# A change to a kernel

A Trainium2 kernel in raw Bass. Each change is traced through the code before it is run; then its result is given, and at the end why.

## The inputs

From the reference program:

~~~python
D_MODEL = 1024
BATCH = 1
SEQ = 512
DEPTH = 1
SB_HEADS = 16
SB_HEAD_DIM = 64
SB_WIDTH = SB_HEADS * SB_HEAD_DIM
RET_HEADS = 4
RET_QK_DIM = 256
RET_V_DIM = 2 * RET_QK_DIM
RET_QK_WIDTH = RET_HEADS * RET_QK_DIM
RET_V_WIDTH = RET_HEADS * RET_V_DIM
N_BRANCH = 2
BLOCK = 128
D_FF = -(-8 * D_MODEL // (3 * 256)) * 256
ROPE_BASE = 10000.0
EPS = 1e-6
N_MOD = 6
IN_SPLITS = (SB_WIDTH, 2 * SB_WIDTH, 3 * SB_WIDTH,
             3 * SB_WIDTH + RET_QK_WIDTH,
             3 * SB_WIDTH + 2 * RET_QK_WIDTH,
             3 * SB_WIDTH + 2 * RET_QK_WIDTH + RET_V_WIDTH,
             3 * SB_WIDTH + 2 * RET_QK_WIDTH + 2 * RET_V_WIDTH)
IN_WIDTH = 3 * SB_WIDTH + 2 * RET_QK_WIDTH + 2 * RET_V_WIDTH + N_BRANCH * D_MODEL
MEM_LEN = 256
MIX_WIDTH = D_MODEL
GDN_HEADS = 4
GDN_HEAD_DIM = 128
GDN_WIDTH = GDN_HEADS * GDN_HEAD_DIM
CFM_WIDTH = MIX_WIDTH - GDN_WIDTH
GDN_SHORT_CONV = 4
CHUNK = 64
CFM_KERNEL = 31
XATTN_HEADS = 4
D_FF_2 = 2816
FFN_CONV = 3
def setup_inputs(seed=0):
    out = dict(first_inputs(seed))
    for name, value in second_inputs(seed + 1).items():
        if name != "x":
            out[name + "_2"] = value
    return out
def setup_inputs(seed=0):
    import zlib
    import numpy as np
    out = dict(_drawn_inputs(seed))
    spreads = {}
    factors = {'g_norm1': 3.233,
     'b_branch': 8.0,
     'g_norm2': 3.221,
     'cfm_ln_b_2': 4.643,
     'ffn_conv_b_2': 3.966,
     'cfm_dw_b_2': 2.728}
    for name, (base, spread) in spreads.items():
        noise = np.random.default_rng([zlib.crc32(name.encode()), seed]).standard_normal(out[name].shape)
        drawn = base * np.exp(spread * noise) if base else spread * noise
        out[name] = jnp.asarray(drawn.astype(out[name].dtype))
    for name, factor in factors.items():
        out[name] = (out[name] * factor).astype(out[name].dtype)
    return out
~~~

## The kernel

This version passes the check below. Parts that the changes do not touch are left out, as marked.

~~~python
from contextlib import ExitStack, contextmanager
import numpy as np
import concourse.bass as bass
from concourse import mybir
F32 = mybir.dt.float32
F32R = mybir.dt.float32r
BF16 = mybir.dt.bfloat16
ALU = mybir.AluOpType
ACT = mybir.ActivationFunctionType
AX = mybir.AxisListType
P = 128
D = 1024
KT = D // P
T = 512
# ... lines 15 to 18 left out
AHEAD = RING - 1
# ... lines 20 to 24 left out
D_FF = 2816
FT = D_FF // P
# ... lines 27 to 32 left out
CONV_F = 3
# ... lines 34 to 44 left out
class At:
    def __init__(self, c, i=None, m=0):
        self.c, self.i, self.m = c, i, m
    def __add__(self, k):
        return At(self.c + k, self.i, self.m)
    def val(self):
        return self.c if self.i is None else self.i * self.m + self.c
    def slot(self, n):
        assert self.m % n == 0
        return self.c % n
    def div(self, n):
        assert self.m % n == 0
        return At(self.c // n, self.i, self.m // n)
# ... lines 58 to 60 left out
    def own(self, ins):
        ins.then_inc(self.sem, 1)
        self.at = self.at + 1
        self.eng.wait_ge(self.sem, self.at.val())
    def next(self, n=1):
        self.at = self.at + n
        self.eng.wait_ge(self.sem, self.at.val())
# ... lines 68 to 70 left out
def loop(eng, n, counts):
    start = [c.at.c for c, _ in counts]
    with eng.Fori(0, n) as i:
        for (c, per), s in zip(counts, start):
            c.at = At(s, i, per)
        yield i
        for (c, per), s in zip(counts, start):
            assert c.at.c == s + per, (str(c.sem), c.at.c - s, per)
    for (c, per), s in zip(counts, start):
        c.at = At(s + n * per)
PHASES = [
    ("sb_v", 8), ("sb_qk", 24), ("sb_out", 8), ("ret", 64), ("merge", 8), ("out", 8),
    ("ff_in", 44), ("ff_out", 24),
    ("gdn_in", 28), ("mix_out", 8), ("kv", 16), ("xq", 8), ("xo", 8), ("up", 44), ("down", 24),
# ... lines 85 to 91 stand in the diff
LEVELS = 7
COLS = [
    ("c", 8), ("b_ada", 48), ("g_norm1", 8), ("b_branch", 16), ("g_norm2", 8), ("g_final", 8),
    ("norm_g", 48), ("mem_g", 8), ("gdn_conv", 3 * GDN_H * CONV_G), ("cfm_conv", CFM_T * CONV_C), ("cfm_b", CFM_T),
    ("ln_g", CFM_T), ("ln_b", CFM_T), ("gdn_g", 1), ("a_log", 1), ("dt_bias", 1),
    ("ff_conv", 2 * FT * CONV_F), ("ff_conv_b", 2 * FT),
# ... lines 98 to 104 left out
U0, N_UNITS = starts(PHASES)
T0, _ = starts(TILES)
C0, N_COLS = starts(COLS)
# ... lines 108 to 129 left out
def build_program(nc, dram):
    ctx = ExitStack()
    with ctx:
# ... lines 133 to 148 left out
        x_hi = fixed("x_hi", (P, KT, T), F32R)
        x_lo = fixed("x_lo", (P, KT, T), F32R)
        cols = fixed("cols", (P, N_COLS))
# ... lines 152 to 171 left out
        tn = fixed("tn", (P, 2, T))
# ... lines 173 to 180 left out
        gate_t = tn
# ... lines 182 to 207 left out
        (ht, h_hi, h_lo), _ = overlay(
            over, ("ht", (P, 2, T), F32), ("h_hi", (P, FT, T), F32R), ("h_lo", (P, FT, T), F32R))
# ... lines 210 to 223 left out
        def product(m):
            return [sqacc[:], sqt[:], tn[:, 0, :], tn[:, 1, :], late[:, 0, :], late[:, 1, :], late[:, 2, :],
# ... lines 226 to 237 left out
        ht2 = sqt
        (g_hi, g_lo), _ = overlay(over, ("g_hi", (P, FT, T), F32R), ("g_lo", (P, FT, T), F32R))
        (yv2,), _ = overlay(x_at, ("yv2", (P, KT, T), F32))
        acc = ctx.enter_context(nc.psum_tensor("acc", [P, 2 * T], F32))
        aux = ctx.enter_context(nc.psum_tensor("aux", [P, 6 * T], F32))
        rs = aux[:, 5 * T:6 * T]
        def bank(t):
# ... lines 245 to 251 stand in the diff
        hi_ready, lo_ready, unit_used = sem("hi_ready"), sem("lo_ready"), sem("unit_used")
        acc_free = [sem("acc_free0"), sem("acc_free1")]
        S = {n: sem(n) for n in (
            "dve_step", "act_step", "pool_step",
            "decay_free", "decay_loaded", "consts_loaded", "x_loaded", "tables_loaded", "consts_ready", "stored",
            "ada0_loaded0", "ada0_loaded1", "ada0_loaded2", "ada0_loaded3", "ada1_loaded", "ada_used",
# ... lines 258 to 264 left out
            "resid_ready", "hidden_f", "hidden_hi", "hidden",
            "xg_ready", "xc_ready", "on_hi", "mem_loaded", "nega_ready", "ab_ready", "gb_ready", "gb_turned", "gbt_ready", "gc_done", "egc_ready", "gc_seen",
            "logits_ready", "scaled", "tap_made", "conv_ready", "kvq_ready", "gsq_ready", "gstat_done", "groot_ready", "k_normed", "q_normed",
            "cfin_ready", "gc_row", "egr_ready", "gc_masked", "dec_ready", "beta_row", "kb_ready",
            "kk_done", "xt_ready", "x_turned", "x_first", "kv_turned", "kv_token", "zz_done", "zs_ready",
            "xz_done", "x_upd", "x_new", "qk_done", "at_ready", "wt_done", "nwt_ready", "vnew_done", "vnew_ready", "o_done",
            "o_ready", "s_done", "s_ready", "qe_ready", "cf_pool", "cf_dve", "cfsum_done", "cfc_ready", "cfsq_ready",
# ... lines 272 to 278 stand in the diff
        block = ctx.enter_context(nc.Block())
        @block.sync
        def _(sp_):
            def load(u):
                s = u.slot(RING)
                if u.i is not None or u.c >= RING:
                    sp_.wait_ge(lo_ready, (u + (1 - RING)).val())
                if u.i is None:
                    src = dram["weights"][u.c]
                else:
                    src = dram["weights"][bass.ds(u.val(), 1), :, :].rearrange("a p n -> (a p) n")
                sp_.dma_start(raw[s][:], src).then_inc(raw_loaded[s], 16)
            sp_.dma_start(cols[:], dram["cols"]).then_inc(S["consts_loaded"], 16)
# ... lines 292 to 301 left out
            def load_units(first, end):
                with sp_.Fori(0, (end - first) // 4) as i:
# ... lines 304 to 309 left out
            with sp_.Fori(0, RET_H) as i:
                for j in range(16):
                    if 6 <= j < 14:
                        n = At(2 * KT + j - 6, i, 8)
                        sp_.wait_ge(S["ada_used"], n.val())
                        sp_.dma_start(ada1[:], dram["ada"][bass.ds(n.val(), 1), :, :]
                                      .rearrange("a p n -> (a p) n")).then_inc(S["ada1_loaded"], 16)
                    load(At(U0["ret"] + j, i, 16))
                    if j == 3:
                        sp_.wait_ge(S["decay_free"], i + 1)
                        sp_.dma_start(decay[:], dram["tables"][:, bass.ds(i * T + 2 * T, T)]
# ... lines 321 to 331 left out
        def _(pool):
            step = Count(pool, S["pool_step"])
            rsq, used = Count(pool, S["rsq_ready"]), Count(pool, S["rsq_used"])
            def add_square(k):
                rsq.next()
                if k:
                    used.own(nc.gpsimd.tensor_tensor(sqacc[:], sqacc[:], tn[:, k % 2, :], ALU.add))
                if k == KT - 1:
                    pool.sem_inc(S["sq_ready"], 1)
# ... lines 341 to 344 left out
            def split_lo(u):
                s = u.slot(RING)
                pool.wait_ge(hi_ready, (u + 1).val())
                nc.gpsimd.tensor_tensor(w_lo[s][:], raw[s][:], w_hi[s][:].bitcast(F32),
                                        ALU.subtract).then_inc(lo_ready, 1)
            def split_units(first, end):
                with pool.Fori(0, (end - first) // RING) as i:
# ... lines 352 to 372 left out
            pool.sem_inc(S["cf_pool"], 1)
# ... lines 374 to 381 left out
            split_units(U0["kv"] + RING, U0["up"])
            split_units(U0["up"], NU)
        @block.scalar
        def _(act):
# ... lines 386 to 389 left out
            def split_hi(u):
                if u.i is None and u.c >= NU:
                    return
                s = u.slot(RING)
                act.wait_ge(raw_loaded[s], (u.div(RING).val() + 1) * 16)
                if u.i is not None or u.c >= RING:
                    act.wait_ge(unit_used, (u + (1 - RING)).val())
                f(w_hi[s][:], raw[s][:]).then_inc(hi_ready, 1)
# ... lines 398 to 403 left out
            def norm_hi(shift):
                for k in range(KT):
                    own["normed"].next()
                    own["norm_hi"].own(f(x_hi[:, k, :], tn[:, k % 2, :], ACT.Identity,
                                         bias=mod[:, shift * KT + k:shift * KT + k + 1]))
            def square_tile(k):
                if k >= 3:
                    own["rsq_used"].next()
                own["rsq_ready"].own(f(tn[:, k % 2, :] if k else sqacc[:], resid[:, k, :], ACT.Square))
            def scaled_tile(k, gain):
                own["res_ready"].next()
                own["norm_hi"].own(f(x_hi[:, k, :], resid[:, k, :], scale=gain[:, k:k + 1]))
# ... lines 416 to 431 left out
            for half in range(2):
                for j in range(4):
                    split_hi(At(4 * half + j + AHEAD))
                act.wait_ge(unit_used, 4 * half + 4)
# ... lines 436 to 440 left out
            def qk_tile(u, t, dst, scale):
                split_hi(u + AHEAD)
                act.wait_ge(unit_used, (u + 1).val())
# ... lines 444 to 446 left out
            def pair(p):
# ... lines 448 to 478 left out
                act.wait_ge(unit_used, (u + 1).val())
                step.own(f(gates[:, p, :], bank(t), ACT.Identity, bias=cols[:, C0["b_branch"] + p:C0["b_branch"] + p + 1]))
                nc.scalar.sem_inc(acc_free[t.slot(2)], 1)
# ... lines 482 to 489 left out
            with loop(act, RET_H, [(own["rv_ready"], 4), (own["tile_done"], 8), (own["oraw_ready"], 4),
# ... lines 491 to 495 left out
                act.wait_ge(unit_used, (u0 + 8).val())
                for b in range(NB):
                    own["rv_ready"].own(f(rv[:, b, :], aux[:, (2 + b) * T:(3 + b) * T]))
                def gate(e):
                    split_hi(u0 + 8 + e + AHEAD)
                    act.wait_ge(unit_used, (u0 + 8 + e + 1).val())
                    own["gate_ready"].own(f(gate_t[:, e % 2, :], bank(At(e)), ACT.Silu))
                    nc.scalar.sem_inc(acc_free[e % 2], 1)
# ... lines 504 to 508 left out
                for e in range(RET_VT):
                    own["tile_done"].next()
                    own["oraw_ready"].own(f(oraw[:, e, :], bank(At(e))))
                    nc.scalar.sem_inc(acc_free[e % 2], 1)
# ... lines 513 to 522 left out
            with loop(act, 2, [(own["gate_ready"], 4), (own["merged_f"], 4), (own["merged_hi"], 4)]) as i:
                for n in range(4):
                    u = At(U0["merge"] + n, i, 4)
                    split_hi(u + AHEAD)
                    act.wait_ge(unit_used, (u + 1).val())
                    own["gate_ready"].own(f(gate_t[:, n % 2, :], bank(At(n)), ACT.Sigmoid,
                                            bias=cols[:, bass.ds(i * 4 + (C0["b_branch"] + KT + n), 1)]))
                    nc.scalar.sem_inc(acc_free[n % 2], 1)
# ... lines 531 to 538 left out
            with loop(act, FT // 2, [(own["gate_ready"], 2), (own["hidden_f"], 2), (own["hidden_hi"], 2)]) as i:
                for n in range(2):
                    u, t = At(U0["ff_in"] + 2 * n, i, 4), At(2 * n)
                    split_hi(u + AHEAD)
                    act.wait_ge(unit_used, (u + 1).val())
                    own["gate_ready"].own(f(gate_t[:, n, :], bank(t), ACT.Silu))
                    nc.scalar.sem_inc(acc_free[t.slot(2)], 1)
# ... lines 546 to 566 left out
            def free(t):
                nc.scalar.sem_inc(acc_free[t.slot(2)], 1)
# ... lines 569 to 645 left out
            for c in range(NB):
                own["x_turned"].next()
                act.wait_ge(unit_used, U0["gdn_in"] + 28)
# ... lines 649 to 678 left out
            def output_hi(c):
                own["on_ready"].next()
                own["on_hi"].own(f(chunk(x_hi, c), chunk(vf, c)))
# ... lines 682 to 699 left out
            roots(bank(At(T0["mix_out"] + 1)), 1.0 / (CFM_T * P), bank(At(T0["mix_out"] + 1)), own["rs_ready"])
# ... lines 701 to 703 left out
            for k in range(CFM_T):
                own["cfn_ready"].next()
                step.own(f(cfy[:, k, :], cfy[:, k, :], ACT.Silu, bias=cols[:, C0["ln_b"] + k:C0["ln_b"] + k + 1]))
                own["norm_hi"].own(f(x_hi[:, GDN_H + k, :], cfy[:, k, :]))
# ... lines 708 to 723 left out
            for n in range(KT):
                u, t = At(U0["kv"] + n), At(T0["kv"] + n)
                split_hi(u + AHEAD)
                act.wait_ge(unit_used, (u + 1).val())
                own["km_ready"].own(f(kmt[:, n, :], bank(t)[:, 0:MEM]))
                free(t)
                if n:
                    scaled_tile(n - 1, norm_g[2])
            for half in range(2):
# ... lines 733 to 738 left out
                act.wait_ge(unit_used, U0["kv"] + 12 + 4 * half)
# ... lines 740 to 749 left out
            def turned(h):
                own["px_turned"].next()
                own["pxt_ready"].own(f(pxt[:, h % 2, :], aux[:, 4 * T:6 * T]))
            def values_hi(h):
                for d in range(2):
                    own["tile_done"].next()
                    own["xo_hi_ready"].own(f(xo_hi[:, 2 * h + d, :], bank(At(T0["xq"] + V_AT[2 * h + d]))))
# ... lines 757 to 778 left out
            split_hi(At(U0["up"] + AHEAD))
            root(1.0 / D)
            for k in range(KT):
                own["res_ready"].next()
                own["norm_hi"].own(f(x_hi[:, k, :], resid[:, k, :], scale=norm_g[4][:, k:k + 1]))
                own["rsq_ready"].own(f(yv_o[:, k, :], resid[:, k, :], ACT.Square))
            split_hi(At(U0["up"] + 4))
            split_hi(At(U0["up"] + 5))
            root(1.0 / D)
            split_hi(At(U0["up"] + 6))
            split_hi(At(U0["up"] + 7))
            def first_tap(m, src, n):
                own["scaled"].next()
                w = cols[:, bass.ds(n * CONV_F + (C0["ff_conv"] + CONV_F - 1), 1)]
                b = cols[:, bass.ds(n + C0["ff_conv_b"], 1)]
                own["conv0_ready"].own(f(tn[:, m, :], src, ACT.Identity, scale=w, bias=b))
            def gate_half():
                own["conv2_ready"].next()
                own["silu2_ready"].own(f(tn[:, 0, :], tn[:, 0, :], ACT.Silu))
            def hidden_half(n):
                own["conv2_ready"].next()
                own["hidden_f"].next()
# ... lines 801 to 826 stand in the diff
        def _(dve):
            own = {n: Count(dve, S[n]) for n in S}
            step = own["dve_step"]
            V = nc.vector
            def col(name, k):
                return cols[:, bass.ds(k + C0[name], 1)]
            def free(t):
                V.sem_inc(acc_free[t.slot(2)], 1)
            def at_tile(buf, k):
                return buf[:, bass.ds(k, 1), :].rearrange("p a n -> p (a n)")
# ... lines 837 to 839 left out
            def evict(dst, t, end=None):
                (end or step).own(V.tensor_tensor(dst, bank(t), rs_sb, ALU.mult))
                free(t)
# ... lines 843 to 869 left out
            step.own(V.tensor_tensor(mod[:, 0:2 * KT], aux[:, 4 * T:4 * T + 2 * KT],
                                     cols[:, C0["b_ada"]:C0["b_ada"] + 2 * KT], ALU.add))
            step.own(V.scalar_tensor_tensor(gain1[:], mod[:, KT:2 * KT], 1.0,
                                            cols[:, C0["g_norm1"]:C0["g_norm1"] + KT], ALU.add, ALU.mult))
            def norm(gain, shift):
                own["rs_ready"].next()
                def low(k):
                    own["norm_hi"].next()
                    own["x_ready"].own(V.scalar_tensor_tensor(x_lo[:, k, :], tn[:, k % 2, :], shift[:, k:k + 1],
                                                              x_hi[:, k, :].bitcast(F32), ALU.add, ALU.subtract))
                for k in range(KT):
                    own["normed"].own(V.scalar_tensor_tensor(tn[:, k % 2, :], resid[:, k, :], gain[:, k:k + 1], rs,
# ... lines 882 to 887 left out
            def pair_values(p):
                own["vp_ready"].own(V.tensor_copy(vp, v_sb[:, :, bass.ds(p * P, P)]))
            def out_lo(t, p):
                own["osb_hi_ready"].next()
                own["osb_ready"].own(V.tensor_tensor(at_tile(osb_lo, p), bank(t), at_tile(osb_hi, p).bitcast(F32),
                                                     ALU.subtract))
                free(t)
            def qk_low(t, hi, lo, scale):
                own["qk_hi_ready"].next()
                own["qk_ready"].own(V.scalar_tensor_tensor(lo[:], bank(t), scale, hi[:].bitcast(F32), ALU.mult, ALU.subtract))
                free(t)
            def pair(p):
# ... lines 900 to 908 left out
                def low(h):
                    own["sp_hi_ready"].next()
                    own["sp_split"].own(V.tensor_tensor(sp_lo[h][:], sp[h][:], sp_hi[h][:].bitcast(F32), ALU.subtract))
# ... lines 912 to 931 left out
            for n in range(PAIRS):
                t = At(32 + n)
                own["gate_ready"].next()
                dve.wait_ge(unit_used, U0["sb_out"] + n + 1)
                own["msb_ready"].own(V.tensor_tensor(msb[:, n, :], bank(t), gates[:, n, :], ALU.mult))
                free(t)
# ... lines 938 to 943 left out
            def rotate(u, dst):
                a, b = bank(At(0)), bank(At(1))
                dve.wait_ge(unit_used, (u + 1).val())
                step.own(V.tensor_tensor(dst[:, 0, :], a, cos, ALU.mult))
                step.own(V.tensor_tensor(dst[:, 1, :], a, sin, ALU.mult))
                free(At(0))
                dve.wait_ge(unit_used, (u + 2).val())
                step.own(V.tensor_tensor(sqt[:], b, sin, ALU.mult))
                step.own(V.tensor_tensor(dst[:, 0, :], dst[:, 0, :], sqt[:], ALU.subtract))
                step.own(V.tensor_tensor(sqt[:], b, cos, ALU.mult))
                free(At(1))
                own["qk_rot"].own(V.tensor_tensor(dst[:, 1, :], dst[:, 1, :], sqt[:], ALU.add))
            def square(src, first, last):
                end = own["sq_ready"] if last else step
                if first:
                    end.own(V.tensor_tensor(sqacc[:], src, src, ALU.mult))
                else:
                    step.own(V.tensor_tensor(sqt[:], src, src, ALU.mult))
# ... lines 962 to 965 left out
            with loop(dve, RET_H, [(own["recip_ready"], 1), (own["rs_ready"], 1), (step, 10 + 3 + 6 + 1 + 1 + 16), (own["qk_rot"], 2), (own["ada_used"], 8), (own["ada1_loaded"], 16 * KT),
# ... lines 967 to 981 left out
                V.sem_inc(S["decay_free"], 1)
# ... lines 983 to 999 left out
                for n in range(KT):
                    if n % 2 == 0:
                        own["tile_done"].next()
                    else:
                        dve.wait_ge(unit_used, (u0 + 12 + n // 2 + 1).val())
# ... lines 1005 to 1025 left out
            with loop(dve, 2, [(step, 12)]) as i:
                for n in range(4):
                    dve.wait_ge(unit_used, At(U0["out"] + n + 1, i, 4).val())
                    residual(At(n), i * 4 + n, 2)
            V.sem_inc(S["sq_ready"], 1)
# ... lines 1031 to 1033 left out
            with loop(dve, FT // 2, [(own["gate_ready"], 2), (own["hidden_f"], 2), (own["hidden_hi"], 2),
                                     (own["hidden"], 2)]) as i:
                for n in range(2):
                    u, t = At(U0["ff_in"] + 2 * n + 1, i, 4), At(2 * n + 1)
                    own["gate_ready"].next()
                    dve.wait_ge(unit_used, (u + 1).val())
# ... lines 1040 to 1042 left out
                    own["hidden"].own(V.tensor_tensor(at_tile(h_lo, i * 2 + n), ht[:, n, :],
                                                      at_tile(h_hi, i * 2 + n).bitcast(F32), ALU.subtract))
# ... lines 1045 to 1049 left out
            for n in range(KT):
# ... lines 1051 to 1053 left out
                else:
                    dve.wait_ge(unit_used, U0["ff_out"] + 12 * (n // 4 + 1))
# ... lines 1056 to 1084 left out
            def next_residual(y, gain, x_gain):
# ... lines 1086 to 1106 left out
                V.sem_inc(S["sq_ready"], 1)
# ... lines 1108 to 1110 left out
            def up_residual():
# ... lines 1112 to 1130 left out
                V.sem_inc(S["sq_ready"], 1)
# ... lines 1132 to 1140 left out
            dve.wait_ge(unit_used, U0["gdn_in"] + 1)
# ... lines 1142 to 1156 left out
            def cfm_tile(n):
                t = t0 + CFM + 2 * n
                dve.wait_ge(unit_used, U0["gdn_in"] + CFM + 2 * n + 1)
# ... lines 1160 to 1172 left out
                dve.wait_ge(unit_used, U0["gdn_in"] + CFM + 2 * n + 2)
# ... lines 1174 to 1217 left out
            def conv_tile(k):
                t, y = t0 + KVQ + k, qkvf[:, k, :]
                dve.wait_ge(unit_used, U0["gdn_in"] + KVQ + k + 1)
                own["scaled"].own(V.tensor_tensor(bank(t), bank(t), rs_sb, ALU.mult))
# ... lines 1222 to 1256 left out
            def gate_tile(n):
                dve.wait_ge(unit_used, U0["gdn_in"] + GATE + n + 1 if n < GDN_H - 1 else U0["gdn_in"] + 28)
# ... lines 1259 to 1284 left out
            for n in range(n_solve):
# ... lines 1286 to 1295 left out
                else:
                    own["x_upd"].own(V.tensor_tensor(xt[c], xt[c], aux[:, (4 + b) * T:(5 + b) * T], ALU.subtract))
# ... lines 1298 to 1318 left out
            def output_low(c):
                own["on_hi"].next()
                own["xg_ready"].own(V.tensor_tensor(chunk(x_lo, c), chunk(vf, c), chunk(x_hi, c).bitcast(F32), ALU.subtract))
# ... lines 1322 to 1331 left out
            for k in range(CFM_T):
                own["cfc_ready"].own(V.scalar_tensor_tensor(cfy[:, k, :], bank(At(T0["mix_out"])), -1.0 / (CFM_T * P),
# ... lines 1334 to 1340 left out
            for k in range(CFM_T):
                own["cfn_ready"].own(V.scalar_tensor_tensor(cfy[:, k, :], cfy[:, k, :], param("ln_g", k),
                                                            bank(At(T0["mix_out"] + 1)), ALU.mult, ALU.mult))
                if k == 0:
                    gated_output(2)
            for k in range(CFM_T):
                own["norm_hi"].next()
                own["xc_ready"].own(V.tensor_tensor(x_lo[:, GDN_H + k, :], cfy[:, k, :], x_hi[:, GDN_H + k, :].bitcast(F32),
                                                    ALU.subtract))
# ... lines 1350 to 1353 left out
            def sublayer_tile(t, dst):
                step.own(V.tensor_copy(dst, bank(t)))
                free(t)
                step.own(V.tensor_tensor(sqt[:], dst, dst, ALU.mult))
                step.own(V.tensor_tensor(sqacc[:], sqacc[:], sqt[:], ALU.add))
            def end_squares():
                V.sem_inc(S["sq_ready"], 1)
# ... lines 1361 to 1365 left out
            for n in range(KT):
                dve.wait_ge(unit_used, U0["mix_out"] + n + 1)
# ... lines 1368 to 1371 left out
                else:
                    sublayer_tile(At(T0["mix_out"] + (n if n < 2 else n - 2)), yv[:, n, :])
# ... lines 1374 to 1379 left out
                elif n == 5:
                    own["mem_hi_ready"].next()
                    own["mem_ready"].own(V.tensor_tensor(mem_lo[:], memf[:], mem_hi[:].bitcast(F32), ALU.subtract))
# ... lines 1383 to 1385 left out
            def queries(n):
                dve.wait_ge(unit_used, U0["xq"] + n + 1)
                evict(qx[:, n, :], At(T0["xq"] + Q_AT[n]), own["qx_ready"])
# ... lines 1389 to 1401 left out
            def out_low(h):
                for d in range(2):
                    t, k = At(T0["xq"] + V_AT[2 * h + d]), 2 * h + d
                    own["xo_hi_ready"].next()
                    own["xo_ready"].own(V.tensor_tensor(xo_lo[:, k, :], bank(t), xo_hi[:, k, :].bitcast(F32), ALU.subtract))
                    free(t)
# ... lines 1408 to 1428 left out
            for n in range(KT):
                dve.wait_ge(unit_used, U0["xo"] + n + 1)
                if n < 4:
                    step.own(V.tensor_copy(yv_o[:, n, :], aux[:, n * T:(n + 1) * T]))
                    sublayer_sums(yv_o[:, n, :])
                else:
                    sublayer_tile(At(T0["xo"] + n - 4), yv_o[:, n, :])
# ... lines 1436 to 1470 stand in the diff
                    if n < 3:
                        own["tile_done"].next()
                    else:
                        dve.wait_ge(unit_used, At(U0["down"] + 12, i, 12).val())
                    sublayer_tile(At(T0["down"] + n, i, 4), at_tile(yv2, i * 4 + n))
            end_squares()
# ... lines 1477 to 1482 left out
        def _(pe):
# ... lines 1484 to 1487 left out
            def wait_bank(t):
                if t.i is not None or t.c >= 2:
                    pe.wait_ge(acc_free[t.slot(2)], t.div(2).val())
            def weights(u):
                pe.wait_ge(lo_ready, (u + 1).val())
                return w_hi[u.slot(RING)], w_lo[u.slot(RING)]
            def three(out, a_hi, a_lo, b_hi, b_lo, first, last):
                M(out, a_hi, b_hi, start=first, stop=False)
                M(out, a_hi, b_lo, start=False, stop=False)
                return M(out, a_lo, b_hi, start=False, stop=last)
            def wt(w, k):
                return w[:, k * P:(k + 1) * P]
            def pair_tiles(u, t, hi, lo, ready):
                wait_bank(t)
                wait_bank(t + 1)
                w = [weights(u), weights(u + 1)]
                for k in range(KT):
                    ready.next()
                    for j, (wh, wl) in enumerate(w):
                        m = three(bank(t + j), wt(wh, k), wt(wl, k), hi[:, k, :], lo[:, k, :], k == 0, k == KT - 1)
                        if k == KT - 1:
                            m.then_inc(unit_used, 1)
# ... lines 1510 to 1516 left out
            def tile(u, t, hi, lo, width=T, extra=0):
                wait_bank(t)
                wh, wl = weights(u)
                for k in range(KT):
                    if extra and k == KT - 1:
                        weights(u + extra)
                    m = three(bank(t)[:, 0:width], wt(wh, k), wt(wl, k), hi[:, k, :], lo[:, k, :], k == 0, k == KT - 1)
                m.then_inc(unit_used, 1 + extra)
            def token_tiles(u, banks, hi=x_hi, lo=x_lo, ready=None):
                for j in range(4):
                    wh, wl = weights(u + j)
                    for kk in range(2):
# ... lines 1529 to 1531 left out
                        for b, bk in enumerate(banks):
                            m = three(aux[:, bk * T:(bk + 1) * T],
                                      hi[:, k, b * P:(b + 1) * P], lo[:, k, b * P:(b + 1) * P],
                                      wh[:, kk * T:(kk + 1) * T], wl[:, kk * T:(kk + 1) * T], k == 0, k == KT - 1)
                    m.then_inc(unit_used, 1)
            def column_sums(at_, sources, blocks=NB):
                for k, src in enumerate(sources):
                    for b in range(blocks):
                        m = M(aux[:, at_ + b:at_ + b + 1], src[:, b * P:(b + 1) * P], ones[:, 0:1],
# ... lines 1541 to 1557 left out
            def modulation(src, m=0):
                for n in range(KT):
                    at_ = 4 * T + m * KT + n
                    ins = M(aux[:, at_:at_ + 1], src[:, n * P:(n + 1) * P], ones[:, 0:1], start=True, stop=True)
# ... lines 1562 to 1572 left out
            tile(At(8), At(0), x_hi, x_lo)
            tile(At(9), At(1), x_hi, x_lo)
# ... lines 1575 to 1607 left out
            def gate_half(u, t, first):
                if first:
                    wait_bank(t)
                wh, wl = weights(u)
                for k in range(0, KT // 2) if first else range(KT // 2, KT):
                    m = three(bank(t), wt(wh, k), wt(wl, k), x_hi[:, k, :], x_lo[:, k, :], k == 0, k == KT - 1)
                if not first:
                    m.then_inc(unit_used, 1)
# ... lines 1616 to 1645 left out
            with loop(pe, RET_H, [(own["qk_rot"], 2), (own["rv_ready"], 4), (own["rsc_ready"], 1), (own["sq_ready"], 1), (own["recip_ready"], 1),
# ... lines 1647 to 1676 left out
                def project(n, e):
                    wh, wl = weights(u0 + 12 + n // 2)
                    at_, t = (n % 2) * RET_VT + e, t0 + 12 + n
                    m = three(bank(t), wt(wh, at_), wt(wl, at_), orh[:, e, :], orl[:, e, :], e == 0, e == RET_VT - 1)
                    if e == RET_VT - 1:
                        m.then_inc(unit_used if n % 2 else S["tile_done"], 1)
# ... lines 1683 to 1702 left out
            def down(phase, t0, hi, lo):
# ... lines 1704 to 1706 left out
                with pe.Fori(0, 2) as i:
                    for n in range(4):
                        t = At(t0 + n, i, 4)
                        wait_bank(t)
                        for k in range(FT):
                            if n == 0 and k >= FT - 2:
                                pe.wait_ge(S["hidden"], (done + (k + 3 - FT)).val())
                            at_ = n * FT + k
                            u = At(U0[phase] + at_ // KT, i, 12)
                            if at_ % KT == 0 or k == 0:
                                wh, wl = weights(u)
                            m = three(bank(t), wt(wh, at_ % KT), wt(wl, at_ % KT), hi[:, k, :], lo[:, k, :],
                                      k == 0, k == FT - 1)
                            if at_ == 4 * FT - 1:
                                weights(u + 1)
                                m.then_inc(unit_used, 2)
                            elif at_ % KT == KT - 1:
                                m.then_inc(unit_used, 1)
# ... lines 1725 to 1739 left out
            wh, wl = weights(g0)
# ... lines 1741 to 1745 left out
            m.then_inc(unit_used, 1)
# ... lines 1747 to 1861 left out
            early = n_solve - NB
# ... lines 1863 to 1877 left out
            for n in range(n_solve):
                if n < 2:
                    own["x_first"].next()
                elif n >= NB:
                    pe.wait_ge(S["x_upd"], n - NB + 1 if n <= early + 2 else n - 2)
# ... lines 1883 to 1887 left out
                if n:
                    if n - 1 >= NB:
                        pe.wait_ge(S["x_new"], n - NB if n - 1 < early else min(n - 2, early))
# ... lines 1891 to 1962 left out
            mix_w = [weights(mix_u + n) for n in range(4)]
            def gated(n, first, end, last):
                out, (wh, wl) = mix_banks[n][:, first:end], mix_w[n]
                for k in range(GDN_H):
                    M(out, wt(wh, k), x_hi[:, k, first:end], start=n != 1 and first == 0 and k == 0, stop=False,
                      skip_group_check=True)
                    M(out, wt(wh, k), x_lo[:, k, first:end], start=False, stop=False, skip_group_check=True)
                    m = M(out, wt(wl, k), x_hi[:, k, first:end], start=False, stop=last and k == GDN_H - 1,
                          skip_group_check=True)
                return m
            def channels(n, k):
                out, (wh, wl) = mix_banks[n], mix_w[n]
                M(out, wt(wh, k), x_hi[:, k, :], start=n == 1 and k == GDN_H, stop=False, skip_group_check=True)
                M(out, wt(wh, k), x_lo[:, k, :], start=False, stop=False, skip_group_check=True)
                M(out, wt(wl, k), x_hi[:, k, :], start=False, stop=False, skip_group_check=True)
# ... lines 1978 to 1993 left out
            for n in range(4):
                gated(n, 0 if n == 1 else half, T, True).then_inc(unit_used, 1)
                if n == 0:
                    memory_sums()
            for n in range(4, 8):
                tile(mix_u + n, mix_t + (n - 2), x_hi, x_lo)
            stat()
            own["mem_ready"].next()
            for n in range(KT):
                tile(At(U0["kv"] + n), At(T0["kv"] + n), mem_hi, mem_lo, width=MEM)
# ... lines 2004 to 2010 left out
            def queries(n):
                tile(At(U0["xq"] + n), At(T0["xq"] + Q_AT[n]), x_hi, x_lo)
# ... lines 2013 to 2022 left out
            def turn_probabilities(h):
                own["pxn_ready"].next()
                if h:
                    pe.wait_ge(S["pxt_ready"], h)
# ... lines 2027 to 2031 left out
            def value(h):
                own["pxt_ready"].next()
                for d in range(2):
                    t, k = At(T0["xq"] + V_AT[2 * h + d]), 2 * h + d
# ... lines 2036 to 2040 left out
            def project(n, first, end):
                wh, wl = weights(At(U0["xo"] + n))
                for k in range(first, end):
                    m = three(aux[:, n * T:(n + 1) * T], wt(wh, k), wt(wl, k), xo_hi[:, k, :], xo_lo[:, k, :],
                              k == 0, k == KT - 1)
                if end == KT:
                    m.then_inc(unit_used, 1)
# ... lines 2048 to 2065 left out
            own["xo_ready"].next(4)
# ... lines 2067 to 2073 left out
            own["xo_ready"].next(2)
            project(0, 4, 6)
            project(1, 4, 6)
            own["xo_ready"].next(2)
# ... lines 2078 to 2081 left out
            for n in range(4, KT):
                tile(At(U0["xo"] + n), At(T0["xo"] + n - 4), xo_hi, xo_lo)
            stat_spread()
            def up_part(n, first, end):
                wh, wl = weights(At(U0["up"] + n))
                for k in range(first, end):
                    m = three(up_bank(n), wt(wh, k), wt(wl, k), x_hi[:, k, :], x_lo[:, k, :], k == 0, k == KT - 1)
                if end == KT:
                    m.then_inc(unit_used, 1)
            wait_bank(At(T0["up"]))
            wait_bank(At(T0["up"] + 1))
            for k in range(KT):
                own["x_ready"].next()
                for n in range(4):
                    up_part(n, k, k + 1)
            stat()
            up_part(4, 0, KT // 2)
# ... lines 2099 to 2109 stand in the diff
    k, n = w.shape
    return w.reshape(k // P, P, n // P, P).transpose(2, 1, 0, 3).reshape(n // P, P, k)
def token_units(w):
    k, n = w.shape
    return w.reshape(k // (2 * P), 2, P, n // T, T).transpose(3, 0, 2, 1, 4).reshape(-1, P, UNIT)
def zeros(n):
    return np.zeros((n, P, UNIT), np.float32)
# ... lines 2117 to 2121 left out
def down_units(w):
    f = w.reshape(FT, P, KT, P).transpose(2, 0, 1, 3).reshape(2, 4 * FT // KT, KT, P, P).transpose(0, 1, 3, 2, 4)
    f = f.reshape(2, 4 * FT // KT, P, UNIT)
# ... lines 2125 to 2139 left out
def halves_in_turn(v):
    return np.moveaxis(v.reshape(v.shape[:-1] + (2, FT, P)), -3, -2).reshape(v.shape)
def columns(v):
    return v.reshape(-1, P).T
def weight_stream(i):
# ... lines 2145 to 2156 left out
    return {
# ... lines 2158 to 2170 left out
        "up": interleave(feature_units(i["ffn_w_up_2"][0][:, :D_FF]), feature_units(i["ffn_w_up_2"][0][:, D_FF:])),
        "down": down_units(i["ffn_w_down_2"][0]),
    }
def parameter_columns(i):
    return {
# ... lines 2176 to 2183 left out
        "ff_conv": tap_columns(halves_in_turn(i["ffn_conv_w_2"][0])),
        "ff_conv_b": columns(halves_in_turn(i["ffn_conv_b_2"][0])),
    }
def laid_out(i):
# ... lines 2188 to 2193 left out
    arrays = {
        "weights": np.concatenate([stream[n] for n, _ in PHASES]), "ada": ada,
        "cols": np.concatenate([params[n] for n, _ in COLS], 1), "small": small, "tables": tables, "x": x,
# ... lines 2197 to 2199 left out
def kernel(**inputs):
# ... lines 2201 to 2204 left out
    dram = {n: nc.dram_tensor(f"in_{n}", a.shape, mybir.dt.from_np(a.dtype), kind="ExternalInput").ap()
            for n, a in arrays.items()}
    dram["out"] = nc.dram_tensor("out", (P, KT, T), F32, kind="ExternalOutput").ap()
# ... lines 2208 to 2211 left out
~~~

## The check

Each version is built for the chip and then run in the instruction-level simulator with its race detector on. The run must end, and the outputs must be finite and agree with the reference within bounds. A version can fail by a data race, a semaphore race, a deadlock, NaN or inf, wrong values, a read of memory that it has not written, or a refusal by the build. The simulator fills memory that was never written with NaN and refuses most reads of bytes that still belong to an earlier tile.

## Change 1, to the kernel above

~~~diff
--- before.py
+++ after.py
@@ -85,7 +85,7 @@
 ]
 TILES = [
     ("first", 188), ("gdn_in", 25), ("mix_out", 6), ("kv", 8), ("xq", 8), ("x_val", 8), ("xo", 4),
-    ("up", 40), ("down", 8),
+    ("up", 22), ("down", 8),
 ]
 AB, CFM, KVQ, GATE = 0, 1, 9, 21
 Q_AT, V_AT = (0, 1, 2, 3, 4, 5, 8, 9), (6, 7, 10, 11, 12, 13, 14, 15)
@@ -245,7 +245,8 @@
             b = t.slot(2)
             return acc[:, b * T:(b + 1) * T]
         def up_bank(n):
-            return aux[:, (n - 2) * T:(n - 1) * T] if 2 <= n < 6 else bank(At(T0["up"] + (n if n < 2 else n - 4)))
+            j = n if n < 6 else (n - 6) % 4
+            return aux[:, (j - 2) * T:(j - 1) * T] if j >= 2 else acc[:, j * T:(j + 1) * T]
         def sem(name):
             return ctx.enter_context(nc.semaphore(name))
         raw_loaded = [sem(f"raw_loaded{s}") for s in range(RING)]
@@ -272,7 +273,7 @@
             "cfn_ready", "osq_ready", "ostat_done", "on_ready",
             "memsq_ready", "memstat_done", "memroot_ready", "memn_ready", "mem_hi_ready", "mem_ready",
             "km_ready", "vm_ready", "qx_ready", "xs_done", "xmax_ready", "px_ready", "pxn_ready", "px_turned",
-            "pxt_ready", "xo_hi_ready", "xo_ready", "conv0_ready", "conv2_ready", "silu2_ready",
+            "pxt_ready", "xo_hi_ready", "xo_ready", "conv0_ready", "up_free", "conv2_ready", "silu2_ready",
         )}
         NU = N_UNITS
         SC = SB_DIM ** -0.5
@@ -801,26 +802,26 @@
                 own["hidden_hi"].own(f(at_tile(g_hi, n), ht2[:]))
             def at_tile(buf, k):
                 return buf[:, bass.ds(k, 1), :].rearrange("p a n -> p (a n)")
+            early = {1: (8, 9), 2: (10, None), 3: (11, None)}
             for n in range(4):
-                if 2 * n + AHEAD >= 8:
-                    split_hi(At(U0["up"] + 2 * n + AHEAD))
+                a, b = early.get(n, (None, None))
+                if a:
+                    split_hi(At(U0["up"] + a))
                 first_tap(0, up_bank(2 * n), 2 * n)
+                if b:
+                    split_hi(At(U0["up"] + b))
+                first_tap(1, up_bank(2 * n + 1), 2 * n + 1)
                 gate_half()
-                if 2 * n + 1 + AHEAD >= 8:
-                    split_hi(At(U0["up"] + 2 * n + 1 + AHEAD))
-                first_tap(1, up_bank(2 * n + 1), 2 * n + 1)
                 hidden_half(n)
             with loop(act, FT // 2 - 2, [(own["scaled"], 4), (own["conv0_ready"], 4), (own["conv2_ready"], 4),
                                          (own["silu2_ready"], 2), (own["hidden_f"], 2), (own["hidden_hi"], 2)]) as i:
-                u, t = At(U0["up"] + 8, i, 4), At(T0["up"] + 4, i, 4)
                 for n in range(2):
-                    split_hi(u + 2 * n + AHEAD)
-                    first_tap(0, bank(t + 2 * n), i * 4 + (8 + 2 * n))
+                    for m in range(2):
+                        split_hi(At(U0["up"] + 12 + 2 * n + m, i, 4))
+                        first_tap(m, up_bank(8 + 2 * n + m), i * 4 + (8 + 2 * n + m))
                     gate_half()
-                    split_hi(u + 2 * n + 1 + AHEAD)
-                    first_tap(1, bank(t + 2 * n + 1), i * 4 + (9 + 2 * n))
                     hidden_half(i * 2 + (4 + n))
-            for u in range(U0["down"], U0["down"] + 24):
+            for u in range(U0["down"] + 1, U0["down"] + 24):
                 split_hi(At(u + AHEAD))
             root(1.0 / D)
         @block.vector
@@ -1436,35 +1437,46 @@
             end_squares()
             invert()
             up_residual()
-            def up_taps(m, src, u, n):
+            def up_scaled(n, u):
                 dve.wait_ge(unit_used, (u + 1).val())
+                src = up_bank(n)
                 own["scaled"].own(V.tensor_tensor(src, src, rs_sb, ALU.mult))
+            def up_taps(n, c):
+                m, src = n % 2, up_bank(n)
                 own["conv0_ready"].next()
                 for d in range(1, CONV_F):
-                    w, y = cols[:, bass.ds(n * CONV_F + (C0["ff_conv"] + CONV_F - 1 - d), 1)], tn[:, m, d:]
+                    w, y = cols[:, bass.ds(c * CONV_F + (C0["ff_conv"] + CONV_F - 1 - d), 1)], tn[:, m, d:]
                     ins = V.scalar_tensor_tensor(y, src[:, 0:T - d], w, y, ALU.mult, ALU.add)
                     (step if d < CONV_F - 1 else own["conv2_ready"]).own(ins)
-            def up_hidden(n):
+                j = n if n < 6 else (n - 6) % 4
+                if j < 2:
+                    V.sem_inc(acc_free[j], 1)
+                elif j < 4:
+                    V.sem_inc(S["up_free"], 1)
+            def up_block(n, u, c, ahead=True):
+                up_scaled(2 * n + 1, u + 1)
+                up_taps(2 * n, c)
+                up_taps(2 * n + 1, c + 1)
                 own["silu2_ready"].next()
                 own["hidden_f"].own(V.tensor_tensor(ht2[:], tn[:, 0, :], tn[:, 1, :], ALU.mult))
+                if ahead:
+                    up_scaled(2 * n + 2, u + 2)
+            def up_low(k):
                 own["hidden_hi"].next()
-                own["hidden"].own(V.tensor_tensor(at_tile(g_lo, n), ht2[:], at_tile(g_hi, n).bitcast(F32), ALU.subtract))
+                own["hidden"].own(V.tensor_tensor(at_tile(g_lo, k), ht2[:], at_tile(g_hi, k).bitcast(F32), ALU.subtract))
+            up_scaled(0, At(U0["up"]))
             for n in range(4):
-                for m in range(2):
-                    u = 2 * n + m
-                    up_taps(m, up_bank(u), At(U0["up"] + u), u)
-                    if u < 2 or u >= 6:
-                        free(At(T0["up"] + (u if u < 2 else u - 4)))
-                up_hidden(n)
-            with loop(dve, FT // 2 - 2, [(step, 4), (own["scaled"], 4), (own["conv0_ready"], 4), (own["conv2_ready"], 4),
+                up_block(n, At(U0["up"] + 2 * n), 2 * n)
+                up_low(n)
+            with loop(dve, FT // 2 - 3, [(step, 4), (own["scaled"], 4), (own["conv0_ready"], 4), (own["conv2_ready"], 4),
                                          (own["silu2_ready"], 2), (own["hidden_f"], 2), (own["hidden_hi"], 2),
                                          (own["hidden"], 2)]) as i:
                 for n in range(2):
-                    for m in range(2):
-                        t = At(T0["up"] + 4 + 2 * n + m, i, 4)
-                        up_taps(m, bank(t), At(U0["up"] + 8 + 2 * n + m, i, 4), i * 4 + (8 + 2 * n + m))
-                        free(t)
-                    up_hidden(i * 2 + (4 + n))
+                    up_block(4 + n, At(U0["up"] + 8 + 2 * n, i, 4), i * 4 + (8 + 2 * n))
+                    up_low(i * 2 + (4 + n))
+            for n in range(FT - 2, FT):
+                up_block(n, At(U0["up"] + 2 * n), 2 * n, ahead=n < FT - 1)
+                up_low(n)
             step.own(V.memset(sqacc[:], 0.0))
             with loop(dve, 2, [(step, 12), (own["tile_done"], 3)]) as i:
                 for n in range(4):
@@ -2099,11 +2111,21 @@
             spread_rs()
             up_part(4, KT // 2, KT)
             up_part(5, 0, KT)
-            tile(At(U0["up"] + 6), At(T0["up"] + 2), x_hi, x_lo)
-            tile(At(U0["up"] + 7), At(T0["up"] + 3), x_hi, x_lo)
-            with pe.Fori(0, FT // 2 - 2) as i:
-                for k in range(4):
-                    tile(At(U0["up"] + 8 + k, i, 4), At(T0["up"] + 4 + k, i, 4), x_hi, x_lo)
+            def up_tile(n, u):
+                wh, wl = weights(u)
+                for k in range(KT):
+                    m = three(up_bank(n), wt(wh, k), wt(wl, k), x_hi[:, k, :], x_lo[:, k, :], k == 0, k == KT - 1)
+                m.then_inc(unit_used, 1)
+            for n in (6, 7):
+                wait_bank(At(T0["up"] + n - 4))
+                up_tile(n, At(U0["up"] + n))
+            with loop(pe, FT // 2 - 2, [(own["up_free"], 2)]) as i:
+                for n in range(8, 12):
+                    if n < 10:
+                        own["up_free"].next()
+                    else:
+                        wait_bank(At(T0["up"] + n - 6, i, 2))
+                    up_tile(n, At(U0["up"] + n, i, 4))
             down("down", T0["down"], g_hi, g_lo)
             stat_spread()
 def feature_units(w):
~~~

### Trace

1. The diff, hunk by hunk.
- `TILES`: "up" goes from 40 to 22 tiles, which moves `T0["down"]`.
- `up_bank`: units n ≥ 6 rotate over `acc` 0, `acc` 1, `aux` 0, `aux` 1 by `(n - 6) % 4`.
- `S`: a new semaphore, `up_free`.
- ScalarE: `split_hi` is rescheduled, both `first_tap` calls precede `gate_half`, and the down loop starts at `U0["down"] + 1`.
- VectorE: the stage is split into `up_scaled`, `up_taps`, `up_block` and `up_low`, with a loop of 8 trips and a tail n = 20, 21; it increments `acc_free[j]` or `up_free`.
- TensorE: `up_tile`, waiting on `up_free` or on `wait_bank`.

2. Bank map. FT = 22, so there are 44 units. Units 0, 1 use `acc` 0, 1, and units 2 to 5 use `aux` 0 to 3. Units 6, 7 use `acc`, 8, 9 use `aux` 0, 1, 10, 11 use `acc`, and so on up to 42, 43, where (42−6)%4 = 0 gives `acc`. In the loops the static index (8 to 12) stands for the unit 4i higher, which has the same residue. VectorE's lookahead uses `up_bank(12)`, j = 2, `aux` 0, and this is the bank that the next trip reads as `up_bank(8)`. The map is consistent across the engines.

3. Count of `acc` tiles: units 0, 1, then the pairs 6/7, 10/11, up to 42/43, which is 10 pairs. The total is 22, but the new constant 22 is paired with `T0["down"]` = `T0["up"]` + 22. `T0["up"]` = 188+25+6+8+8+8+4 = 247, which is odd, and `T0["down"]` = 269.

4. Does the odd base matter? `bank(t)` takes `b = t.slot(2)`. The old `up_bank(0)` was `bank(At(247))`, which is `acc` 1, and unit 1 took tile 248, `acc` 0. The new `up_bank` ignores `T0`: unit 0 is `acc` 0 and unit 1 is `acc` 1. The waits still go through `At(T0["up"] + ...)`, while the frees use `acc_free[j]`. The two numberings are therefore crossed, unless `starts` (left out) pads them; the sum of the printed constants says 247.

5. First pair. `wait_bank(At(247))` waits `acc_free[1] >= 123` and `wait_bank(At(248))` waits `acc_free[0] >= 124`. Both stand before any `up_part`, so both banks are free whichever unit takes which. This pair is safe.

6. Semaphore values. Even tiles 0 to 246 number 124, and odd tiles 1 to 245 number 123. Before the up phase, `acc_free[0]` therefore ends at 124 and `acc_free[1]` at 123. In the new code `up_taps(0)` (unit 0, `acc` 0) raises `acc_free[0]` to 125, and `up_taps(1)` (unit 1, `acc` 1) raises `acc_free[1]` to 124.

7. Unit 6. TensorE runs `wait_bank(At(T0["up"] + n - 4))` with n = 6, tile 249, slot 1, value 124. This waits `acc_free[1] >= 124`, which is met after `up_taps(1)`. It then writes `up_bank(6)` = `acc` 0, last read by `up_taps(0)`, which precedes `up_taps(1)` on VectorE, each tap awaited by `own`. Unit 6 is held longer than needed but is safe.

8. Unit 7: tile 250, slot 0, waits `acc_free[0] >= 125`, met after `up_taps(0)`. It writes `acc` 1, read by unit 1's taps. The wait on its own does not cover them. However, TensorE's sequencer has already passed the wait for unit 6, `acc_free[1] >= 124`, which follows `up_taps(1)` and the `conv0_ready` of ScalarE's read. That earlier wait closes it.

9. Loop. With n = 10 the tile is `At(251, i, 2)`: slot 1, value 125 + i. With n = 11 it is `At(252, i, 2)`: slot 0, value 126 + i. At i = 0, unit 10 waits `acc_free[1] >= 125`, raised by unit 7's taps, and writes `acc` 0 (unit 6, earlier). Unit 11 comes behind that wait. At i = 8, unit 42 waits 133 = 123 + 10, the tenth `acc` 1 free, unit 39. The pattern stays safe. Can the longer wait lock? `up_taps(7)` needs `up_scaled(8)` only afterwards, and VectorE's furthest lookahead before taps of 7 is unit 7 itself, which TensorE issued before unit 10. No cycle there.

10. Down phase. Up ends with `acc_free[0]` = 135 and `acc_free[1]` = 134. Tile 269 waits `acc_free[1] >= 134`, unit 43's taps, and writes `acc` 1. Tile 270 waits `acc_free[0] >= 135` and writes `acc` 0. Both match. The same holds if the base were even, when the numberings coincide.

11. `up_free`. It is incremented for j = 2, 3: units 2, 3, 8, 9, up to 40, 41, 20 in all; units 4, 5 (j = 4, 5) do not increment. TensorE waits 2i+1 before unit 8+4i and 2i+2 before 9+4i. At i = 0 the values 1, 2 are units 2, 3; at i = 1 they are 3, 4, units 8, 9; at i = 8 they are 17, 18, units 36, 37 before 40, 41. Each is the previous user of the bank. One engine increments in order after an `own` wait, so no wait is ambiguous.

12. `split_hi` order. Units 8, 9, 10, 11 come in the prologue, 12 to 47 in the loop (down+0 to down+3), and the tail starts at down+1+AHEAD. `RING` is left out; the old condition `2n + AHEAD >= 8`, which continues at 8 + AHEAD, and the loops by 4 fit RING = 4, so the tail starts at down+4. The sequence has no gap or repeat.

13. Does `split_hi` lock? `split_hi(u)` waits `unit_used >= u − 3`, meaning unit u−4 is done. At n = 1, unit 8 needs unit 4, and unit 9 needs unit 5, neither of which needs later VectorE work. Unit 10 at n = 2 needs unit 6 (taps of 1, done in block 0). Unit 11 needs 7. In the loop `split_hi(12 + ..)` precedes `first_tap` of unit 8 + .., needing only that same unit, whose weights were split four earlier. Unit 9 needs `up_free` from unit 3; unit 10 needs taps of 7. All of these lie behind.

14. VectorE and ScalarE hand-off. The order is scaled(2n+1), taps(2n), taps(2n+1), product, scaled(2n+2), low. `gate_half` waits the first `conv2_ready` (unit 2n), then `Silu` runs on `tn[:, 0]` while VectorE works on `tn[:, 1]`. The next `first_tap` writes `tn` after `hidden_half` waited `hidden_f`, so the product has read it. `ht2` is rewritten after the previous `up_low`, awaited by `own`. ScalarE reads bank 2n while VectorE scales bank 2n+1, a different bank. VectorE reads a bank only after its `conv0_ready`. The lookahead scaled(2n+2) before low(n) needs no `hidden`.

15. Counts. Per VectorE trip: scaled 4, step 4, conv0 4, conv2 4, the others 2, matching the asserts. Blocks number 4 + 16 + 2 = 22, and scaled 1 + 44 − 1 = 44, against ScalarE's 8 + 36. Column indices c match the units. `up_free` is reached on TensorE as `own["up_free"]`; the definition of that `own` is left out, other names of `S` are used through it.

16. Weighing. No step led to a failure. The riskiest new access is unit 7's write (and 11, 15, ...) into `acc` 1 under a wait on `acc_free[0]`, closed by the preceding `wait_bank` of the even unit. The version should pass.

Verdict before the run: it passes the check (chance of passing: 80 in 100).

### Result

The version passed the check.

## Why change 1 passed

A near version failed with a data race:

~~~text
RaceCondition: Single-core race (core 0)
READ(raw3_52) without proper synchronization with prior op WRITE(raw3_52) that updates raw_loaded3 to 1232, but this READ only waited on raw_loaded3 >= 1216. The prior op is SDMA packets on HWDGE queue of SP (qSPDynamicHW) engines 0,1,2,3,4,5,6,7,8,9,10,11,12,13,14,15 (#365 on engine 0).
Prior Instruction I-568 :  SP DMACopy out=[dt.float32@raw3_52_set:[[1024, 128], [1, 1024]], R64[SP_bcreg0_lo:SP_bcreg0_hi]] in=[dt.float32@in_weights_set:R[SP_tmp_566][[1024, 128], [1, 1024]], R64[SP_bcreg0_lo:SP_bcreg0_hi]] queue=qSPDynamicHW mode=Copy oob_is_err=True cce_op=AluOpType.bypass single_packet=False ant_dge_precooked=True  update:S[raw_loaded3]+=16
[cut]
~~~

From that version to this one:

~~~diff
--- before.py
+++ after.py
@@ -822,5 +822,5 @@
                     gate_half()
                     hidden_half(i * 2 + (4 + n))
-            for u in range(U0["down"], U0["down"] + 24):
+            for u in range(U0["down"] + 1, U0["down"] + 24):
                 split_hi(At(u + AHEAD))
             root(1.0 / D)
~~~

The fragile place is ScalarE's `split_hi` sequence. The rule comes from the code: each unit is split exactly once, in order, because `hi_ready`, `lo_ready` and `raw_loaded` count units.

`U0["up"]` = 256 and `U0["down"]` = 300. The message's numbers fit RING = 4, AHEAD = 3. The new loop, `split_hi(At(U0["up"] + 12 + 2 * n + m, i, 4))` over 9 trips, ends at 256 + 15 + 32 = 303. The old loop ended at 302, so its tail rightly began at 303. The line `range(U0["down"] + 1, U0["down"] + 24)` moves the tail's start to 304.

The near version kept `U0["down"]` and split unit 303 twice. That split waits on `raw_loaded3` >= (75 + 1) × 16 = 1216, the value in the message. The write raising it to 1232 is the load of unit 307 into the same slot. That load waits only for `lo_ready` >= 304, met after the first split of 303 and its `split_lo`, so nothing orders the repeated read against it.

The message is cut before the reader. It is likely the repeated `split_hi`. Pool's `split_lo` of 307, released early by the extra `hi_ready`, fits the same numbers, but Pool's equally early read of slot 0 for unit 304 would come before it. Both readers follow from the repeated split, which the one differing line removes. The passing version on a chip: not run.

The trace in hindsight. Step 12 decided it: splits 8 to 47, tail at down+4, no repeat. It inferred RING = 4, whose own line is left out, from the old condition and the loops by 4; the message's 1216 and 1232 (units 303, 307) bear that out. Step 16 ranked unit 7's write into `acc` 1 riskiest, while the near version broke at step 12's line.

Step 14 is false in "VectorE reads a bank only after its `conv0_ready`": `up_scaled` reads and rewrites the bank earlier, under `unit_used`; only the taps wait on `conv0_ready`.

Steps 3 to 11 and 15 recount correctly (247, 269, 124/123, 135/134, 20). Steps 4 and 6 rested on left-out `starts` and earlier frees, step 13 on `spread_rs`, step 15 on TensorE's `own`; the pass settles these for the simulator.

To carry over. When a change alters how far a producer runs ahead in a ring whose semaphores count units, list the unit numbers across prologue, loop and tail and confirm that each appears exactly once. A repeated unit rereads a slot already released for reload and shifts every later `hi_ready` count by one.
